# A change to a kernel

A Trainium2 kernel in raw Bass. Each change is traced through the code before it is run; then its result is given, and at the end why.

## The inputs

From the reference program:

~~~python
D_MODEL = 2048
BATCH = 1
SEQ = 256
DEPTH = 2
DEC_BATCH = 1
DEC_SEQ = 64
PAST_LEN = 256
CHUNK = 64
N_A = (DEPTH + 1) // 2
N_C = DEPTH // 2
EPS = 1e-6
RET_HEADS = 8
RET_DK = 128
RET_DV = 128
RET_WIDTH = RET_HEADS * RET_DV
POOL_WINDOWS = (2, 4, 8, 16)
POOL_GROUPS = 4
POOL_WIDTH = D_MODEL // 2
POOL_GROUP_DIM = POOL_WIDTH // POOL_GROUPS
POOL_BUF = max(POOL_WINDOWS) - 1
IN_A = 2 * RET_HEADS * RET_DK + 2 * RET_WIDTH + POOL_WIDTH
ML_HEADS = 8
ML_DK = 128
ML_DV = 256
ML_QK = ML_HEADS * ML_DK
ML_V = ML_HEADS * ML_DV
ML_CONV = 4
IN_C = 2 * ML_QK + 2 * ML_V + 2 * ML_HEADS
D_FF = 5632
FFN_CONV = 3
kernel_name = 'streaming_retention_pool_mlstm_convffn'
_drawn_inputs = setup_inputs
def setup_inputs(seed: int = 0) -> dict:
    key = jax.random.key(seed)
    ks = iter(jax.random.split(key, 40))
    nrm = lambda shape, scale: scale * jax.random.normal(next(ks), shape, jnp.float32)
    return {
        'x_prompt': nrm((BATCH, SEQ, D_MODEL), 1.0),
        'x_sample': nrm((DEC_BATCH, DEC_SEQ, D_MODEL), 1.0),
        'state_ret': nrm((N_A, DEC_BATCH, RET_HEADS, RET_DK, RET_DV), 0.3),
        'cache_pool': nrm((N_A, DEC_BATCH, POOL_BUF, POOL_WIDTH), 1.0),
        'state_mlstm_C': nrm((N_C, DEC_BATCH, ML_HEADS, ML_DK, ML_DV), 0.3),
        'state_mlstm_n': nrm((N_C, DEC_BATCH, ML_HEADS, ML_DK), 0.3),
        'state_mlstm_m': nrm((N_C, DEC_BATCH, ML_HEADS), 1.0),
        'cache_mlstm_conv': nrm((N_C, DEC_BATCH, ML_CONV - 1, 2 * ML_QK), 1.0),
        'cache_ffn_conv': nrm((DEPTH, DEC_BATCH, FFN_CONV - 1, D_FF), 1.0),
        'norm_mix': 1.0 + nrm((DEPTH, D_MODEL), 0.02),
        'norm_ffn': 1.0 + nrm((DEPTH, D_MODEL), 0.02),
        'norm_final': 1.0 + nrm((D_MODEL,), 0.02),
        'w_in_a': nrm((N_A, D_MODEL, IN_A), D_MODEL ** -0.5),
        'w_pool': nrm((N_A, POOL_GROUPS, POOL_GROUP_DIM, POOL_GROUP_DIM), POOL_GROUP_DIM ** -0.5),
        'pool_scale': 1.0 + nrm((N_A, POOL_WIDTH), 0.1),
        'w_out_a': nrm((N_A, RET_WIDTH + POOL_WIDTH, D_MODEL), (RET_WIDTH + POOL_WIDTH) ** -0.5),
        'w_in_c': nrm((N_C, D_MODEL, IN_C), D_MODEL ** -0.5),
        'conv_c_w': nrm((N_C, ML_CONV, 2 * ML_QK), 0.5),
        'conv_c_b': nrm((N_C, 2 * ML_QK), 0.01),
        'b_i': nrm((N_C, ML_HEADS), 0.1),
        'b_f': jnp.linspace(3.0, 6.0, ML_HEADS, dtype=jnp.float32)[None, :] + nrm((N_C, ML_HEADS), 0.1),
        'ml_norm': 1.0 + nrm((N_C, ML_V), 0.02),
        'w_out_c': nrm((N_C, ML_V, D_MODEL), ML_V ** -0.5),
        'w_up': nrm((DEPTH, D_MODEL, D_FF), D_MODEL ** -0.5),
        'w_gate': nrm((DEPTH, D_MODEL, D_FF), D_MODEL ** -0.5),
        'ffn_conv_w': nrm((DEPTH, FFN_CONV, D_FF), 0.6),
        'ffn_conv_b': nrm((DEPTH, D_FF), 0.01),
        'w_down': nrm((DEPTH, D_FF, D_MODEL), D_FF ** -0.5),
    }
def setup_inputs(seed=0):
    import zlib
    import numpy as np
    out = dict(_drawn_inputs(seed))
    spreads = {}
    factors = {'norm_final': 2.91, 'ml_norm': 7.11, 'ffn_conv_b': 7.157}
    for name, (base, spread) in spreads.items():
        noise = np.random.default_rng([zlib.crc32(name.encode()), seed]).standard_normal(out[name].shape)
        drawn = base * np.exp(spread * noise) if base else spread * noise
        out[name] = __import__('jax').numpy.asarray(drawn.astype(out[name].dtype))
    for name, factor in factors.items():
        out[name] = (out[name] * factor).astype(out[name].dtype)
    return out
~~~

## The kernel

This version passes the check below. Parts that the changes do not touch are left out, as marked.

~~~python
from contextlib import ExitStack, contextmanager
import numpy as np
import concourse.bass as bass
from concourse import mybir
F32 = mybir.dt.float32
F32R = mybir.dt.float32r
ALU = mybir.AluOpType
ACT = mybir.ActivationFunctionType
P = 128
D_MODEL, SEQ, DEC_SEQ, PAST_LEN = 2048, 256, 64, 256
T = SEQ + DEC_SEQ
HEADS, DK = 8, 128
RET_DV, ML_DV = 128, 256
POOL_WIDTH, POOL_GROUPS, POOL_BUF = 1024, 4, 15
ML_CONV, FFN_CONV = 4, 3
D_FF, EPS = 5632, 1e-6
KT = D_MODEL // P
FT = D_FF // P
BLOCKS = (16, 16, 12)
RING = 4
UK, UM = 4, 2
UW = UK * UM * P
WIDE_LO = 512 - T
AHEAD = RING - 1
U_HEADS = 0
# ... lines 26 to 29 left out
U_ML = U_FFN0 + FFN_UNITS
U_GATES = U_ML + 4
GATE_UNITS = 2
# ... lines 33 to 48 left out
        self.at, self.width = {}, 0
    def add(self, name, width):
        self.at[name] = (self.width, width)
# ... lines 52 to 61 left out
CON = Layout()
# ... lines 63 to 66 left out
class Count:
    def __init__(self, sem):
        self.sem, self.base, self.n, self.i, self.per = sem, 0, 0, None, 0
    def inc(self, ins):
        ins.then_inc(self.sem, 1)
        self.n += 1
    def value(self):
        known = self.base + self.n
        return known if self.i is None else self.i * self.per + known
# ... lines 76 to 88 left out
    def __init__(self, first, i=None, per=0):
        assert per % RING == 0
        self.first, self.i, self.per = first, i, per
# ... lines 92 to 102 left out
def trunk_kernel(nc, x_in, weights, w_pool_in, cols_in, consts_in, ret_tables_in, ret_state_in, ml_state_in,
                 y_out, ret_out, pool_out, c_out, m_out, conv_out, ffn_out, m_scratch):
    with ExitStack() as ctx:
# ... lines 106 to 115 left out
        rt = sb("rt", T)
        sq_sum, sq_one = sb("sq_sum", T), sb("sq_one", T)
        std = sb("std", T)
# ... lines 119 to 122 left out
        HALF = T // 2
# ... lines 124 to 177 left out
        GW = GE - 2
        g_ext = piece(2 * GE, restart=True)
        g_conv, g_act = piece(2 * GW), piece(2 * GW)
        up = piece(2 * T)
        low_both = piece(4 * T)
        low_gate, low_up = low_both[:, 0:2 * T], low_both[:, 2 * T:4 * T]
        left, left_t = piece(4 * P), piece(4 * P)
# ... lines 185 to 194 stand in the diff
        def turned_block(turned, s, f):
            return turned[f * 32:(f + 1) * 32, 0:3 - s // 2, s, :]
        def token_rows(tok, s, f):
            return tok.rearrange("p (n c) -> p n c", n=3)[s * 32:(s + 1) * 32, 0:3 - s // 2, f * 32:(f + 1) * 32]
        def two(ap, width=T):
            return ap.rearrange("p (m t) -> p m t", m=2)
        def tile(ap, t):
            return ap[:, bass.ds(t * T, T)]
# ... lines 203 to 208 left out
        def highs(ap, t):
            return two(ap[:, bass.ds(t * 2 * T, 4 * T)], 2 * T)[:, :, 0:T]
        def lows(ap, t):
            return two(ap[:, bass.ds(t * 2 * T, 4 * T)], 2 * T)[:, :, T:2 * T]
        def col(name, i=0, at=0):
            return cols[:, bass.ds(i + (COL[name] + at), 1)]
        ident, ones = con[:, CON["ident"]:CON["ident"] + P], con[:, CON["ones"]:CON["ones"] + P]
        eps, eps4 = con[:, CON["eps"]:CON["eps"] + 1], con[:, CON["eps4"]:CON["eps4"] + 1]
        late = con[:, CON["late"]:CON["late"] + SEQ]
        def blocks(ap, width):
# ... lines 219 to 225 stand in the diff
            return gb[:, 2 * b:2 * b + 2, 0:T]
        def lows_of(b):
            return gb[:, 2 * b:2 * b + 2, T:T + WIDE_LO]
        left_bank = ab[:, 1, :].rearrange("p (u c) -> p u c", u=2)
        def both(ap):
            return ap.unsqueeze(1).to_broadcast([P, 2, T])
        def sems(text):
            return [sem(name) for name in text.split()]
# ... lines 234 to 236 left out
        zeros_ready, first_a_hi, first_w_hi, first_a, first_w = sems(
            "zeros_ready first_a_hi first_w_hi first_a first_w")
        mix_loaded, cols_loaded, con_loaded, w_pool_loaded, ret_table_loaded, ret_s0_loaded, c_loaded = sems(
            "mix_loaded cols_loaded con_loaded w_pool_loaded ret_table_loaded ret_s0_loaded c_loaded")
        ret_stored, c_stored, y_stored, rows_stored = sems("ret_stored c_stored y_stored rows_stored")
        hi_ready, lo_ready, unit_used, pair_taken = sems("hi_ready lo_ready unit_used pair_taken")
        a_hi_ready, a_ready, sq_done, pool_step = sems("a_hi_ready a_ready sq_done pool_step")
        norm_sum, norm_std, rt_ready = sems("norm_sum norm_std rt_ready")
        first_squares, first_sum, last_added, last_squares, z_ready, rt_half = sems(
            "first_squares first_sum last_added last_squares z_ready rt_half")
        dve_step, = sems("dve_step")
        qk_raw, qk_ready, ret_intra, v_tok_ready, ret_state, mix_ready = sems(
            "qk_raw qk_ready ret_intra v_tok_ready ret_state mix_ready")
        ret_scores, ret_summed, ret_sq_sum = sems("ret_scores ret_summed ret_sq_sum")
        v_turned, v_tok_act, k_turned, k_tok_ready, k_tok_act, gate_ready = sems(
            "v_turned v_tok_act k_turned k_tok_ready k_tok_act gate_ready")
        gate_tanh, ret_sq, ret_std, mix_hi = sems("gate_tanh ret_sq ret_std mix_hi")
        b_ready, = sems("b_ready")
        pooled_ready, pool_summed, pool_hi = sems("pooled_ready pool_summed pool_hi")
        conv_ready, up_ready, f_ready, gelu_ready, up_hi = sems("conv_ready up_ready f_ready gelu_ready up_hi")
        gates_dve, gates_act, gates_turned, gates_tok = sems(
            "gates_dve gates_act gates_turned gates_tok")
        rows_in_dram, m_loaded = sems("rows_in_dram m_loaded")
        qk_conv, qk_tanh_ready, qk_silu, late_ready, iw_ready, dw_ready, ml_intra, vm_tok_ready = sems(
            "qk_conv qk_tanh_ready qk_silu late_ready iw_ready dw_ready ml_intra vm_tok_ready")
        ml_scores, vm_turned, ml_summed, num_sq_ready, ml_state, ml_var, ml_std, ml_rs = sems(
# ... lines 263 to 270 stand in the diff
            out, f = [], 0
            for k in BLOCKS:
                down_unit, down_pair = unit0 + 4 * k, pair0 + k
                out.append((f, k, unit0, pair0, down_unit, down_pair))
                unit0, pair0, f = down_unit + KT // UM * (k // UK), down_pair + KT // UM, f + k
# ... lines 276 to 278 left out
        def _(sp):
            def load(u):
                if u.i is not None or u.first >= RING:
# ... lines 282 to 285 left out
            def loads(first, count):
                with sp.Fori(0, count // RING) as i:
                    for j in range(RING):
                        load(Unit(first + j, i, RING))
            def head_row(array, h):
                return array[bass.ds(h, 1)].rearrange("o p n -> p (o n)")
            def load_x(n, first, count):
                q = slice(first * T, (first + count) * T)
                sp.dma_start(x[:, q], x_in[:, q]).then_inc(x_loaded[n], 16)
            for k in range(UK):
                part = slice(k * UM * P, (k + 1) * UM * P)
# ... lines 297 to 324 left out
            first = U_HEADS + HEADS * 8 + 8
            loads(first, 8)
            sp.wait_ge(ret_state, HEADS)
            sp.dma_start(ret_out[HEADS - 1], s_new).then_inc(ret_stored, 16)
            loads(first + 8, U_FFN0 + 32 - first - 8)
# ... lines 330 to 335 left out
            def load_m(h):
                sp.dma_start(m_b, m_scratch[bass.ds(h, 1)].to_broadcast([P, TP])).then_inc(m_loaded, 16)
# ... lines 338 to 356 left out
            sp.wait_ge(ml_state, HEADS)
            sp.dma_start(c_out[HEADS - 1], c_new).then_inc(c_stored, 16)
            sp.dma_start(conv_out, conv_rows).then_inc(rows_stored, 16)
            sp.dma_start(m_out, g_m[0:HEADS, 0:2]).then_inc(rows_stored, 16)
# ... lines 361 to 384 stand in the diff
            def add_square(t, sem_, at):
                pool.wait_ge(pool_step, step.value())
                pool.wait_ge(sem_, at)
                pool.wait_ge(cols_loaded, 16)
                step.inc(nc.gpsimd.tensor_tensor(sq_one[:], tile(x, t), tile(x, t), ALU.mult))
                pool.wait_ge(pool_step, step.value())
                step.inc(nc.gpsimd.tensor_tensor(sq_sum[:], sq_sum[:], sq_one[:], ALU.add))
            def squares(norm, pair, pairs=KT // 2):
                if norm > 1:
                    pool.wait_ge(norm_sum, norm)
                step.inc(nc.gpsimd.memset(sq_sum[:], 0.0))
                with counted(pool, pairs, [(step, 4)]) as i:
                    for m in range(2):
                        add_square(i * 2 + m, pair_taken, i + (pair + 1))
                pool.wait_ge(pool_step, step.value())
                nc.gpsimd.tensor_copy(sq_one[:, 0:1], sq_sum[:, 0:1]).then_inc(sq_done, 1)
# ... lines 401 to 413 stand in the diff
                pe.wait_ge(lo_ready, u.number(1))
                if kg == 0 and taken is not None:
                    pe.wait_ge(pair_taken, taken)
                for m in range(outs):
                    for k in range(UK):
                        at = u.slot * UW + (k * outs + m) * P
                        hi, lo = high(act, kg * UK + k), low(act, kg * UK + k)
                        for n, (w, v) in enumerate(((w_hi, hi), (w_hi, lo), (w_lo, hi))):
# ... lines 422 to 432 left out
            def wide_quad(u, q, quads, act, taken, group, apart=False, fresh=None, out=left_bank):
                final, low_first = q == quads - 1, q % 2 == 1
# ... lines 435 to 440 left out
                def next_left():
                    if final:
# ... lines 443 to 449 left out
                def high_weights(p, ms=range(UM)):
                    if q == 0:
                        pe.wait_ge(pair_taken, taken + p)
                    for m in ms:
                        for k in range(UK):
                            at, t = u.plus(p).slot * UW + (k * UM + m) * P, (q * UK + k) * 2 * T
                            last = nc.tensor.matmul(gb[:, 2 * p + m, :], w_hi[:, at:at + P], act[:, t:t + 512],
                                                    start=q == k == 0, stop=final and low_first and k == UK - 1)
                    if low_first:
                        last.then_inc(unit_used, 1)
                def low_weights(p, ms=range(UM)):
                    pe.wait_ge(lo_ready, u.number(p + 1))
                    for m in ms:
                        for k in range(UK):
                            at, t = u.plus(p).slot * UW + (k * UM + m) * P, (q * UK + k) * 2 * T
                            last = nc.tensor.matmul(bank(p, m), w_lo[:, at:at + P], act[:, t:t + T],
                                                    start=False, stop=final and not low_first and k == UK - 1)
                    if not low_first:
                        last.then_inc(unit_used if UM - 1 in ms else last_half, 1)
                if apart and final:
# ... lines 470 to 487 left out
            def small(out, lhs, rhs, start=True, stop=True):
                return nc.tensor.matmul(out, lhs, rhs, start=start, stop=stop)
            def first_norm():
                pe.wait_ge(con_loaded, 16)
                pe.wait_ge(first_sum, 1)
                small(ab[:, 0, 0:T], ones, first_sq[:, 0:T]).then_inc(norm_sum, 1)
            def norm(k):
                pe.wait_ge(sq_done, k)
                small(ab[:, 0, 0:T], ones, sq_sum[:]).then_inc(norm_sum, 1)
            def turn(out, src, width, parts=P):
                return nc.tensor.transpose(out, src, ident[0:parts, 0:parts])
            def ret_scores_of(h):
# ... lines 500 to 502 left out
                small(ab[:, 2, SEQ + P:SC], k_pad[:, SEQ:3 * P], q_t[:, SEQ:T]).then_inc(ret_scores, 1)
# ... lines 504 to 518 left out
            def ret_square_sum(h):
                pe.wait_ge(ret_sq, h + 1)
                small(ab[:, 1, 0:T], ones, o_sq).then_inc(ret_sq_sum, 1)
# ... lines 522 to 646 left out
            def ml_scores_of(h):
# ... lines 648 to 654 left out
                small(ab[:, 2, TP:4 * P], k[:, s:s + P], q[:, s:s + P]).then_inc(ml_scores, 1)
# ... lines 656 to 663 left out
            def ml_sums(h):
# ... lines 665 to 668 left out
                small(ab[:, 0, 0:VW], sm_t[:, 0:P], v0)
                small(ab[:, 1, 0:VW], sm_t[:, P:SEQ], v0, stop=False)
                small(ab[:, 1, 0:VW], sm_t[:, SEQ:TP], v1, start=False)
                small(ab[:, 2, 0:VW], sm_t[:, TP:4 * P], v2, stop=False)
                small(ab[:, 2, 0:VW], q_iw, c_in, start=False)
                k0, k1, k2 = (kw_tok[:, n * P:(n + 1) * P] for n in range(3))
                small(ab[:, 3, 0:VW], k0, v0, stop=False)
                small(ab[:, 3, 0:VW], k1, v1, start=False)
                small(ab[:, 0, VW:VW + P], k2, v2[:, 0:P])
                small(ab[:, 1, VW:2 * VW - P], k2, v2[:, P:VW]).then_inc(ml_summed, 1)
# ... lines 679 to 685 left out
            for j in range(4):
                pe.wait_ge(a_ready, 16 + 2 * j + 2)
                unit(Unit(U_ML + j), j, 4, a, 0, PR_ML - 1)
                if j == 2:
                    norm(2)
# ... lines 691 to 721 left out
                        if j == 0:
                            ml_turn_h(i * 2 + (1 + d))
            pe.wait_ge(ml_state, HEADS)
# ... lines 725 to 740 stand in the diff
                if not u.exists:
                    return
                act.wait_ge(raw_loaded[u.slot], u.turn(16, 16))
                if u.i is not None or u.first >= RING:
                    act.wait_ge(unit_used, u.number(1 - RING))
                at = u.slot * UW
                nc.scalar.activation(w_hi[:, at:at + UW], raw[:, at:at + UW], ACT.Copy).then_inc(hi_ready, 1)
            def a_upper(p, weight, sem_, at):
                act.wait_ge(sem_, at)
                act.wait_ge(mix_loaded if weight == "mix0" else cols_loaded, 16)
                for m in range(2):
                    last = nc.scalar.activation(high(a, p * 2 + m), tile(x, p * 2 + m), ACT.Copy,
                                                scale=col(weight, p * 2, m))
                last.then_inc(a_hi_ready, 1)
            def norm(k):
                act.wait_ge(norm_sum, k + 1)
                nc.scalar.activation(std[:], ab[:, 0, 0:T], ACT.Sqrt, scale=1.0 / D_MODEL, bias=eps)\
                    .then_inc(norm_std, 1)
            def ret_gate(h):
                act.wait_ge(pair_taken, h * 2 + 2)
                nc.scalar.activation(tanh_g, z_g, ACT.Tanh, scale=0.5).then_inc(gate_tanh, 1)
            def ret_place_v(h):
                act.wait_ge(v_turned, h + 1)
                for s in (0, 2):
                    for f in range(4):
                        last = nc.scalar.activation(token_rows(v_tok, s, f), turned_block(v_blocks, s, f), ACT.Copy)
                last.then_inc(v_tok_act, 1)
            def ret_place_k(h):
                act.wait_ge(k_turned, h + 1)
                for s in (0, 2):
                    for f in range(4):
                        last = nc.scalar.activation(token_rows(k_tok, s, f), turned_block(k_blocks, s, f), ACT.Copy)
                last.then_inc(k_tok_act, 1)
            def ret_squares(h):
                act.wait_ge(ret_summed, h + 1)
                nc.scalar.activation(mix, ab[:, 3, 0:T], ACT.Copy)
                nc.scalar.activation(o_sq, ab[:, 3, 0:T], ACT.Square).then_inc(ret_sq, 1)
            def ret_std_of(h):
                act.wait_ge(ret_sq_sum, h + 1)
                nc.scalar.activation(o_std, ab[:, 1, 0:T], ACT.Sqrt, scale=4.0 / RET_DV, bias=eps4)\
                    .then_inc(ret_std, 1)
            def ret_mix(h):
                act.wait_ge(mix_ready, h + 1)
                act.wait_ge(cols_loaded, 16)
                nc.scalar.activation(high(b, h), mix, ACT.Copy).then_inc(mix_hi, 1)
# ... lines 786 to 795 left out
            def pool_upper(j):
                act.wait_ge(pool_summed, j + 1)
                for m in range(2):
                    last = nc.scalar.activation(high(b, HEADS + 2 * j + m), ab[:, 2 + m, 0:T], ACT.Copy,
                                                scale=col("pool_scale", 0, 2 * (POOL_GROUPS - 1 - j) + m))
# ... lines 801 to 856 left out
            def place_left(group, half):
                act.wait_ge(left_turned, group + 1)
                if half == 0:
                    act.wait_ge(left_added, group)
                for tokens in (2 * half, 2 * half + 1):
                    for feats in range(4):
                        last = nc.scalar.activation(left_t_blocks[feats * 32:(feats + 1) * 32, :, tokens, :],
                                                    left_blocks[tokens * 32:(tokens + 1) * 32, :, feats, :], ACT.Copy)
                last.then_inc(left_placed, 1)
            def out_groups(unit0, pair0, weight, extra, group):
# ... lines 867 to 879 left out
                a_upper(KT // UM - 2, weight, pair_taken, pair0 + KT // UM - 1)
# ... lines 881 to 884 left out
            def ffn_gelu(g):
                act.wait_ge(conv_ready, g + 1)
                nc.scalar.activation(g_act, g_conv, ACT.Gelu_apprx_tanh).then_inc(gelu_ready, 1)
            def ffn_upper(g, t):
                act.wait_ge(up_ready, g + 1)
                act.wait_ge(cols_loaded, 16)
# ... lines 891 to 897 stand in the diff
            def ffn(unit0, pair0, k_norm, g0, weight, next_weight, group):
                for n, (f, k, u0, p0, down_u, down_p) in enumerate(ffn_blocks(unit0, pair0)):
                    g = g0 + f // 2
                    for j in range(8):
                        split(Unit(u0 + AHEAD + j))
                        if j == 1 and n == 0:
                            a_upper(KT // UM - 1, weight, pair_taken, p0)
                        if j == 3 and n == 0:
                            norm(k_norm)
# ... lines 907 to 917 left out
                    quads = k // UK
                    final = n == len(BLOCKS) - 1
                    for j in range(2 * quads):
                        split(Unit(down_u + AHEAD + j))
# ... lines 922 to 927 stand in the diff
                        assert not final
                        with act.Fori(0, 3) as i:
                            for j in range(8):
# ... lines 931 to 933 left out
                    else:
                        for m in range(1, 4):
                            for j in range(2 * quads):
                                split(Unit(down_u + AHEAD + 2 * quads * m + j))
                                if j in (1, 2):
                                    done = 2 * m - 3 + j
                                    if next_weight:
                                        a_upper(done, next_weight, pair_taken, down_p + done + 1)
# ... lines 942 to 947 left out
                if next_weight:
                    a_upper(KT // UM - 2, next_weight, pair_taken, down_p + KT // UM - 1)
                else:
                    act.wait_ge(pair_taken, down_p + KT // UM - 1)
                    z_of(KT // UM - 2)
            ffn(U_FFN0, PR_FFN0, 1, 0, "ffn0", "mix1", OUT_GROUPS)
            H8 = slice(0, HEADS)
            def gates(j):
                if j == 0:
                    act.wait_ge(gates_dve, 1)
                    nc.scalar.activation(g_u[H8, :], g_e[H8, :], ACT.Exp, scale=-1.0).then_inc(gates_act, 1)
# ... lines 959 to 961 left out
                if j == 2:
                    act.wait_ge(gates_dve, 3)
                    nc.scalar.activation(g_pair[64:64 + HEADS, 0:T], g_e[H8, :], ACT.Exp, scale=-1.0)
                    nc.scalar.activation(g_rows[H8, T:T + 1], cols[H8, COL["m0"]:COL["m0"] + 1], ACT.Exp,
                                         bias=g_m[H8, 3:4]).then_inc(gates_act, 1)
                    nc.scalar.activation(g_pair[32:32 + HEADS, 0:SEQ], g_pair[H8, 0:SEQ], ACT.Exp,
                                         bias=g_m[H8, 2:3])
                    nc.scalar.activation(g_pair[32:32 + HEADS, SEQ:T], g_pair[H8, SEQ:T], ACT.Exp,
                                         bias=g_m[H8, 3:4]).then_inc(gates_act, 1)
            def qk_tanh_of(h):
                act.wait_ge(qk_conv, h + 1)
                nc.scalar.activation(two(qk_tanh, QW), qk, ACT.Tanh, scale=0.5).then_inc(qk_tanh_ready, 1)
            def ml_weights(h):
                act.wait_ge(late_ready, h + 1)
                nc.scalar.activation(iw_b, m_b[:, SEQ:T], ACT.Exp, scale=-1.0, bias=m_b[:, T + 1:T + 2])\
                    .then_inc(iw_ready, 1)
                nc.scalar.activation(dw, late_x, ACT.Exp, scale=-1.0).then_inc(dw_ready, 1)
# ... lines 979 to 981 left out
            def ml_std_of(h):
                act.wait_ge(ml_var, h + 1)
                nc.scalar.activation(m_std, m_std, ACT.Sqrt, scale=4.0).then_inc(ml_std, 1)
            def ml_h(h):
                act.wait_ge(ml_rs, h + 1)
                for n in range(3):
                    last = nc.scalar.activation(h_n[:, n * ML_DV:(n + 1) * ML_DV], ab[:, n, 0:ML_DV], ACT.Copy,
                                                scale=m_rs[:, n:n + 1])
                last.then_inc(h_ready, 1)
            def o_tanh_of(h):
                act.wait_ge(pair_taken, h * 3 + (PR_ML + 3))
                nc.scalar.activation(o_tanh, o_z, ACT.Tanh, scale=0.5).then_inc(o_tanh_ready, 1)
            def ml_upper(h):
                act.wait_ge(ml_y, h + 1)
                act.wait_ge(cols_loaded, 16)
                for m in range(2):
                    last = nc.scalar.activation(high(b, h * 2 + m), o_z[:, m * T:(m + 1) * T], ACT.Copy,
                                                scale=col("ml_norm", h * 2, m))
# ... lines 1000 to 1016 left out
            for j in range(12 + GATE_UNITS):
                split(Unit(U_ML + AHEAD + j))
                if j == 1:
                    a_upper(KT // UM - 1, "mix1", pair_taken, PR_ML)
                if j == 3:
                    norm(2)
# ... lines 1023 to 1040 left out
            with act.Fori(0, HEADS - 2) as i:
                for j in range(12):
                    split(Unit(U_ML + AHEAD + GATE_UNITS + 24 + j, i, 12))
                    ml_tail(i + 1, j)
# ... lines 1045 to 1059 stand in the diff
            V = nc.vector
            def own():
                dve.wait_ge(dve_step, step.value())
            def split(u):
# ... lines 1064 to 1067 left out
                if u.i is None and U_GATES <= u.first < U_GATES + GATE_UNITS:
# ... lines 1069 to 1080 left out
            def norm(k):
                dve.wait_ge(norm_std, k + 1)
                V.reciprocal(rt[:], std[:]).then_inc(rt_ready, 1)
                dve.wait_ge(rt_ready, k + 1)
# ... lines 1085 to 1102 left out
            def add_wide_to_x(p, b, units, taken):
                own()
                used(units)
                step.inc(V.tensor_tensor(two(tiles(x, p * 2)), banks(b), two(tiles(x, p * 2)), ALU.add))
                own()
                V.tensor_tensor(two(tiles(x, p * 2))[:, :, 0:WIDE_LO], lows_of(b),
                                two(tiles(x, p * 2))[:, :, 0:WIDE_LO], ALU.add).then_inc(pair_taken, 1)
                dve.wait_ge(pair_taken, taken)
            half = slice(0, P // 2), slice(P // 2, P)
            def ret_rotated(h, units, cos, sin):
                used(units)
                for dst, swap, m in ((q_t, q_swap, 0), (k_t, k_swap, 1)):
                    V.tensor_tensor(dst, bank(0, m), cos, ALU.mult)
                    V.tensor_tensor(swap[half[0], :], bank(0, m)[half[1], :], sin[half[1], :], ALU.mult)
# ... lines 1117 to 1128 left out
            def first_qk_scaled():
                dve.wait_ge(qk_raw, 1)
                V.tensor_tensor(q_t, q_t, rt[:], ALU.mult)
                V.tensor_tensor(k_t, k_t, rt[:], ALU.mult).then_inc(qk_ready, 1)
# ... lines 1133 to 1152 left out
            def ret_tail(h, j, stored=True):
                if j == 0:
                    used(h * 8 + 8)
                    V.tensor_tensor(v_t, bank(1, 0), rt[:], ALU.mult)
                    V.tensor_tensor(z_g, bank(1, 1), rt[:], ALU.mult).then_inc(pair_taken, 1)
# ... lines 1158 to 1249 left out
            V.memset(std[:], 0.0).then_inc(zeros_ready, 1)
# ... lines 1251 to 1372 left out
            def ffn_conv(layer, t, g):
# ... lines 1374 to 1376 left out
                for n in range(FFN_CONV):
                    for m in range(2):
# ... lines 1379 to 1382 left out
                        else:
                            if m == 0:
                                own()
                            ins = V.scalar_tensor_tensor(conv[:, m, :], ext[:, m, n:n + GW], w, conv[:, m, :],
# ... lines 1387 to 1392 left out
            def ffn_up(units, group, u):
# ... lines 1394 to 1396 left out
                V.tensor_tensor(two(up), banks(1), r, ALU.mult).then_inc(pair_taken, 1)
# ... lines 1398 to 1416 left out
            def ffn_lower(g, t):
                dve.wait_ge(up_hi, g + 1)
                V.tensor_tensor(lows(b, t), two(up), highs(b, t).bitcast(F32), ALU.subtract).then_inc(f_ready, 1)
# ... lines 1420 to 1568 left out
            def ml_qk(h, units, b):
# ... lines 1570 to 1579 left out
                for n in range(ML_CONV):
                    for m in range(2):
# ... lines 1582 to 1585 left out
                        else:
                            if m == 0:
                                own()
                            ins = V.scalar_tensor_tensor(z[:, m, :], ext[:, m, n:n + QW], w, z[:, m, :],
# ... lines 1590 to 1596 left out
            def ml_silu(h):
                dve.wait_ge(qk_conv, h + 1)
                dve.wait_ge(qk_tanh_ready, h + 1)
                V.scalar_tensor_tensor(qk, two(qk_tanh, QW), 1.0, qk, ALU.add, ALU.mult).then_inc(qk_silu, 1)
# ... lines 1601 to 1617 left out
            def ml_v(h, units, b):
                used(units)
                V.tensor_tensor(two(vm_pad, TP)[:, :, 0:T], banks(b), both(rt[:]), ALU.mult).then_inc(pair_taken, 1)
# ... lines 1621 to 1649 left out
            def ml_rs_of(h):
                dve.wait_ge(ml_std, h + 1)
                V.reciprocal(m_rs, m_std).then_inc(ml_rs, 1)
            def ml_o(h, units, b):
                used(units)
                V.tensor_tensor(two(o_z), banks(b), both(rt[:]), ALU.mult).then_inc(pair_taken, 1)
# ... lines 1656 to 1698 left out
            for j in range(12 + GATE_UNITS):
# ... lines 1700 to 1707 left out
                if j == 3:
                    norm(2)
# ... lines 1710 to 1739 left out
            with counted(dve, HEADS // 2 - 1, [(step, 16)]) as i:
                for d in range(2):
                    first = i * 24 + (U_ML + GATE_UNITS + 24 + 12 * d)
                    for j in range(12):
                        split(Unit(U_ML + AHEAD + GATE_UNITS + 24 + 12 * d + j, i, 24))
                        if j == 0:
                            ml_o(i * 2 + (1 + d), first, 1 - d)
                        ml_tail(i * 2 + (1 + d), j)
                        ml_steps(i * 2 + (2 + d), j, first, d)
# ... lines 1749 to 1754 left out
            ffn(1, U_FFN1, PR_FFN1, 3, FT // 2, "ffn1", None, 32, 2 * OUT_GROUPS + FFN_GROUPS)
            before = x[:, (KT - 4) * T:(KT - 2) * T]
            V.tensor_tensor(sq_before, before, before, ALU.mult).then_inc(squares_before, 1)
            for m in range(2):
                if m == 0:
                    dve.wait_ge(last_half, 1)
                else:
                    used(UNITS)
                step.inc(V.tensor_tensor(tile(x, KT - 2 + m), bank(1, m), tile(x, KT - 2 + m), ALU.add))
                own()
                t = x[:, (KT - 2 + m) * T:(KT - 2 + m) * T + WIDE_LO]
# ... lines 1766 to 1779 stand in the diff
    pos = np.arange(T, dtype=np.float32)
    assert PAST_LEN == SEQ
    inv = (1.0 / (np.float32(10000.0) ** np.linspace(0.0, 1.0, DK // 2, dtype=np.float32))).astype(np.float32)
# ... lines 1783 to 1785 left out
    def put(name, value, rows=P):
        at, width = CON.at[name]
        con[0:rows, at:at + width] = np.asarray(value).reshape(rows, width)
# ... lines 1789 to 1793 left out
    put("ones", np.ones((P, P)))
    put("gamma_l", np.tile(np.exp(DEC_SEQ * lg), (P, 1)))
    fix = np.stack([(2 << j) / np.minimum(np.arange(16) + 1, 2 << j) for j in range(POOL_GROUPS)])
    put("pool_fix", np.tile(fix.reshape(1, -1), (P, 1)))
    put("eps", np.full(P, EPS))
# ... lines 1799 to 1806 left out
def units_of(w):
    k, m = w.shape
    return w.reshape(k // (UK * P), UK, P, m // (UM * P), UM * P).transpose(3, 0, 2, 1, 4).reshape(-1, P, UW)
def kernel(**inputs):
# ... lines 1811 to 1815 left out
    parts = w[:, :4 * HEADS * DK].reshape(D_MODEL, 4, HEADS, DK).transpose(0, 2, 1, 3).reshape(D_MODEL, -1)
    weights[U_HEADS:U_POOL] = units_of(parts)
    weights[0:8] = weights[0:8].reshape(2, 4, P, UW).transpose(1, 0, 2, 3).reshape(8, P, UW)
    weights[U_POOL:U_OUTA] = units_of(w[:, 4 * HEADS * DK:]).reshape(POOL_GROUPS, 4, P, UW)[::-1].reshape(-1, P, UW)
    w = a["w_out_a"][0]
    turned = w[HEADS * RET_DV:].reshape(POOL_GROUPS, -1, D_MODEL)[::-1].reshape(-1, D_MODEL)
    def groups_of(v):
        return units_of(v).reshape(OUT_GROUPS, 2, 4, P, UW).transpose(0, 2, 1, 3, 4).reshape(-1, P, UW)
    weights[U_OUTA:U_FFN0] = groups_of(np.concatenate([w[:HEADS * RET_DV], turned]))
    w = a["w_in_c"][0]
    qk_w = w[:, :2 * HEADS * DK].reshape(D_MODEL, 2, HEADS, DK).transpose(0, 2, 1, 3).reshape(D_MODEL, HEADS, 2 * DK)
    v_w = w[:, 2048:4096].reshape(D_MODEL, HEADS, ML_DV)
    o_w = w[:, 4096:6144].reshape(D_MODEL, HEADS, ML_DV)
    heads_c = units_of(np.stack([qk_w, v_w, o_w], 2).reshape(D_MODEL, -1))
    weights[U_ML:U_GATES] = heads_c[:4]
    weights[U_GATES + GATE_UNITS:U_OUTC] = heads_c[4:]
    g_w = w[:, 6144:].reshape(GATE_UNITS, 2 * UK, P, 2, HEADS).transpose(0, 2, 1, 3, 4)
# ... lines 1833 to 1835 left out
    weights[U_GATES:U_GATES + GATE_UNITS] = gate_units.reshape(GATE_UNITS, P, UW)
    weights[U_OUTC:U_FFN1] = groups_of(a["w_out_c"][0])
    for layer, at in ((0, U_FFN0), (1, U_FFN1)):
        f = 0
        for k in BLOCKS:
            rows = slice(f * P, (f + k) * P)
            gate, up = (units_of(a[n][layer][:, rows]).reshape(k // 2, 4, P, UW) for n in ("w_gate", "w_up"))
            n = 4 * k
            weights[at:at + n] = np.stack([gate, up], 2).reshape(n, P, UW)
            at += n
            n = KT // UM * (k // UK)
            weights[at:at + n] = units_of(a["w_down"][layer][rows]).reshape(4, 2, k // UK, P, UW)\
                .transpose(0, 2, 1, 3, 4).reshape(n, P, UW)
            at += n
            f += k
    w_pool = a["w_pool"][0].reshape(POOL_GROUPS * 2, P, 2 * P).transpose(1, 0, 2).reshape(P, -1)
    x = np.concatenate([a["x_prompt"][0], a["x_sample"][0]])
    x = x.T.reshape(KT, P, T).transpose(1, 0, 2).reshape(P, -1)
    def features(v):
        v = v.reshape(-1, v.shape[-1])
        return v.T.reshape(-1, P, v.shape[0]).transpose(1, 0, 2)
    def by_head(v):
        return v.reshape(P, 2, HEADS, -1).transpose(0, 2, 1, 3)
    cols = np.zeros((P, COL.width), np.float32)
    def put(name, v, rows=P):
        at, width = COL.at[name]
        cols[0:rows, at:at + width] = v.reshape(rows, width)
# ... lines 1863 to 1868 left out
    put("final", features(a["norm_final"]))
# ... lines 1870 to 1886 left out
    for name, shape in (("y", (P, KT * T)), ("ret", (HEADS, P, 2 * RET_DV)), ("pool", (P, 16 * POOL_BUF)),
                        ("c", (HEADS, P, 2 * ML_DV + 2)), ("m", (HEADS, 2)), ("conv", (P, 16 * 6)),
                        ("ffn", (P, 2 * FT * 4))):
        args.append(nc.dram_tensor(f"out_{name}", shape, F32, kind="ExternalOutput").ap())
# ... lines 1891 to 1897 stand in the diff
    conv = got["out_conv"].reshape(P, HEADS, 2, 2, 3)
    ffn = got["out_ffn"].reshape(P, 2, FT, 2, 2)
    out = [y[None, :SEQ], y[None, SEQ:]]
    for g in range(2):
        out += [ret[None, None, :, :, g],
                pool[:, :, g].transpose(2, 1, 0).reshape(1, 1, POOL_BUF, POOL_WIDTH),
                c[None, None, :, :, g * (ML_DV + 1):g * (ML_DV + 1) + ML_DV],
                c[None, None, :, :, g * (ML_DV + 1) + ML_DV],
                got["out_m"][:, g].reshape(1, 1, HEADS),
                conv[:, :, :, g].transpose(3, 2, 1, 0).reshape(1, 1, 3, 2 * HEADS * DK),
                ffn[:, :, :, g].transpose(1, 3, 2, 0).reshape(2, 1, 2, D_FF)]
    return tuple(np.ascontiguousarray(v) for v in out)
~~~

## The check

Each version is built for the chip and then run in the instruction-level simulator with its race detector on. The run must end, and the outputs must be finite and agree with the reference within bounds. A version can fail by a data race, a semaphore race, a deadlock, NaN or inf, wrong values, a read of memory that it has not written, or a refusal by the build. The simulator fills memory that was never written with NaN and refuses most reads of bytes that still belong to an earlier tile. The race detector takes semaphore waits and drains, with what follows from them, as order. Queue order serves between TensorE's matmuls and transposes, except in the row-tile case below; on another engine it does not order a compute instruction's write after an earlier compute instruction's read, whatever the distance. It also counts as data races, when nothing orders them, two engines on one PSUM bank and 32-partition quadrant, reads included; two matmuls from different row tiles of one tiling mode into one bank and quadrant; and two Pool instructions in which different Q7 cores both read or both write the same 16 partitions, the cores being counted from each operand's start partition. A wait on an engine's compute instruction covers its earlier compute instructions. Most reads of SBUF or PSUM bytes last written under another tensor's name are refused, padding included.

## Change 1, to the kernel above

~~~diff
--- before.py
+++ after.py
@@ -185,10 +185,13 @@
         left_blocks, left_t_blocks = (v.rearrange("p (m b t) -> p m b t", m=4, b=4) for v in (left, left_t))
         sq_last, z = piece(2 * T), piece(KT * T)
         sq_before = low_gate
-        def y_piece(ap, half, first, last):
-            return ap[:, (half * KT + first) * HALF:(half * KT + last) * HALF]
+        QT = T // 4
+        band = g_act[:, 0:7 * 32]
+        spread = up[:, 0:4 * P]
+        def y_piece(ap, first, last):
+            return ap[:, first * T:last * T]
         def z_tile(t):
-            return z.rearrange("p (h k t) -> p h k t", h=2, k=KT)[:, :, t, :]
+            return z[:, t * T:(t + 1) * T]
         def token_blocks(at):
             return work[:, at:at + 3 * P].rearrange("p (n s a) -> p n s a", n=3, s=4)
         k_blocks, v_blocks = token_blocks(k_blocks_at), token_blocks(v_blocks_at)
@@ -219,7 +222,8 @@
             return ap.rearrange("p (n t) -> p n t", n=3)[:, :, 0:width]
         gb = ctx.enter_context(nc.psum_tensor("gb", [P, 4, 512], F32))
         ab = ctx.enter_context(nc.psum_tensor("ab", [P, 4, 512], F32))
-        rt_halves = ab[:, 3, 0:HALF], ab[:, 2, 0:HALF]
+        y_root = ab[:, 2, 0:T]
+        Y_PIECES = (0, 1, 3, 5, 7, 9, 11, 13, 15, 16)
         def bank(b, m):
             return gb[:, 2 * b + m, 0:T]
         def banks(b):
@@ -263,8 +267,8 @@
             "ml_scores vm_turned ml_summed num_sq_ready ml_state ml_var ml_std ml_rs")
         h_ready, h_turned, o_tanh_ready, ml_y, ml_y_hi, ml_b_ready = sems(
             "h_ready h_turned o_tanh_ready ml_y ml_y_hi ml_b_ready")
-        y_ready, y_ready_pool, rt_copied, last_half = sems(
-            "y_ready y_ready_pool rt_copied last_half")
+        y_ready, masks_ready, root_spread, last_half = sems(
+            "y_ready masks_ready root_spread last_half")
         gate_scaled, left_summed, left_turned, left_placed, left_added, squares_before = sems(
             "gate_scaled left_summed left_turned left_placed left_added squares_before")
         def ffn_blocks(unit0, pair0):
@@ -361,24 +365,13 @@
             loads(U_OUTC + 12, UNITS - U_OUTC - 12)
             sp.wait_ge(f_ready, FT)
             sp.dma_start(ffn_out, ffn_rows[:]).then_inc(rows_stored, 16)
-            def store_y(half, first, last):
-                sp.dma_start(y_piece(y_out, half, first, last), y_piece(z, half, first, last)).then_inc(y_stored, 16)
-            sp.wait_ge(y_ready_pool, 1)
-            store_y(0, 0, 4)
-            sp.wait_ge(y_ready, 1)
-            store_y(1, 0, 6)
-            sp.wait_ge(y_ready, 2)
-            store_y(1, 6, 11)
-            sp.wait_ge(y_ready_pool, 2)
-            store_y(0, 4, 10)
-            sp.wait_ge(y_ready, 3)
-            store_y(0, 10, 16)
-            sp.wait_ge(y_ready, 4)
-            store_y(1, 11, 16)
+            for n, (first, last) in enumerate(zip(Y_PIECES, Y_PIECES[1:])):
+                sp.wait_ge(y_ready, n + 1)
+                sp.dma_start(y_piece(y_out, first, last), y_piece(z, first, last)).then_inc(y_stored, 16)
             sp.wait_ge(ret_stored, 16 * HEADS)
             sp.wait_ge(c_stored, 16 * HEADS)
             sp.wait_ge(rows_stored, 16 * 4)
-            sp.wait_ge(y_stored, 16 * 6)
+            sp.wait_ge(y_stored, 16 * (len(Y_PIECES) - 1))
         @block.gpsimd
         def _(pool):
             step = Count(pool_step)
@@ -401,13 +394,14 @@
             squares(1, PR_OUTA)
             squares(2, PR_ML - KT // 2)
             squares(3, PR_OUTC)
+            pool.wait_ge(f_ready, FT)
+            step.inc(nc.gpsimd.memset(band, 0.0))
+            step.inc(nc.gpsimd.memset(spread, 0.0))
+            pool.wait_ge(pool_step, step.value())
+            nc.gpsimd.memset(band[:, 3 * 32:4 * 32], 1.0).then_inc(masks_ready, 1)
+            for g in range(4):
+                nc.gpsimd.memset(spread[g * 32:g * 32 + 1, g * P:(g + 1) * P], 1.0).then_inc(masks_ready, 1)
             squares(4, PR_END - KT // 2, KT // 2 - 2)
-            pool.wait_ge(z_ready, KT // UM)
-            pool.wait_ge(rt_half, 1)
-            for first, last in ((0, 4), (4, 10)):
-                y = y_piece(z, 0, first, last).rearrange("p (k t) -> p k t", k=last - first)
-                nc.gpsimd.tensor_tensor(y, y, rt[:, 0:HALF].unsqueeze(1).to_broadcast([P, last - first, HALF]),
-                                        ALU.mult).then_inc(y_ready_pool, 1)
         @block.tensor
         def _(pe):
             def unit(u, kg, groups, act, b, taken=None, outs=UM):
@@ -725,16 +719,25 @@
             out_groups(U_OUTC, PR_OUTC, OUT_GROUPS + FFN_GROUPS, (ml_b_ready, 0, 2), lambda: ml_turn_h(HEADS - 1),
                        out=ab[:, 3, :].rearrange("p (u c) -> p u c", u=2))
             ffn(U_FFN1, PR_FFN1, 3, 24, FT // 2, 2 * OUT_GROUPS + FFN_GROUPS, True)
+            def quarter_sums(squares, first=False, final=False):
+                for g in range(4):
+                    last = small(ab[:, 0, 0:QT], band[:, (3 - g) * 32:(7 - g) * 32], squares[:, g * QT:(g + 1) * QT],
+                                 start=first and g == 0, stop=final and g == 3)
+                return last
+            pe.wait_ge(masks_ready, 5)
             pe.wait_ge(sq_done, 4)
-            small(ab[:, 0, 0:T], ones, sq_sum[:], stop=False)
+            quarter_sums(sq_sum[:], first=True)
+            pe.wait_ge(squares_before, 1)
+            for n in range(2):
+                quarter_sums(sq_before[:, n * T:(n + 1) * T])
             for m in range(2):
-                if m == 0:
-                    pe.wait_ge(squares_before, 1)
-                    for n in range(2):
-                        small(ab[:, 0, 0:T], ones, sq_before[:, n * T:(n + 1) * T], start=False, stop=False)
                 pe.wait_ge(last_squares, m + 1)
-                last = small(ab[:, 0, 0:T], ones, sq_last[:, m * T:(m + 1) * T], start=False, stop=m == 1)
+                last = quarter_sums(sq_last[:, m * T:(m + 1) * T], final=m == 1)
             last.then_inc(norm_sum, 1)
+            pe.wait_ge(rt_half, 1)
+            for g in range(4):
+                last = small(y_root[:, g * QT:(g + 1) * QT], spread[:, g * P:(g + 1) * P], rt[:, 0:QT])
+            last.then_inc(root_spread, 1)
         @block.scalar
         def _(act):
             def split(u):
@@ -891,7 +894,7 @@
                 nc.scalar.activation(highs(b, t), two(up), ACT.Copy).then_inc(up_hi, 1)
             def z_of(p, ms=(0, 1)):
                 for m in ms:
-                    last = nc.scalar.activation(z_tile(p * 2 + m), two(tile(x, p * 2 + m), HALF), ACT.Copy,
+                    last = nc.scalar.activation(z_tile(p * 2 + m), tile(x, p * 2 + m), ACT.Copy,
                                                 scale=col("final", p * 2, m))
                 if 1 in ms:
                     last.then_inc(z_ready, 1)
@@ -922,6 +925,8 @@
                         if j == 2:
                             ffn_gelu(g + k // 2 - 1)
                             ffn_upper(g + k // 2 - 1, k - 2)
+                            if final and not next_weight:
+                                nc.scalar.preload_act_table(ACT.Sqrt)
                         if j == quads:
                             place_left(group, 0)
                     if quads == 4:
@@ -1045,15 +1050,14 @@
                     ml_steps(i + 2, j)
             out_groups(U_OUTC, PR_OUTC, "ffn1", lambda j: ml_tail(HEADS - 1, j), OUT_GROUPS + FFN_GROUPS)
             ffn(U_FFN1, PR_FFN1, 3, FT // 2, "ffn1", None, 2 * OUT_GROUPS + FFN_GROUPS)
-            nc.scalar.preload_act_table(ACT.Sqrt)
             for m in range(2):
                 act.wait_ge(last_added, m + 1)
                 nc.scalar.activation(sq_last[:, m * T:(m + 1) * T], tile(x, KT - 2 + m), ACT.Square)\
                     .then_inc(last_squares, 1)
                 z_of(KT // UM - 1, (m,))
-            norm(4)
-            act.wait_ge(rt_half, 1)
-            nc.scalar.activation(rt_halves[0], rt[:, 0:HALF], ACT.Copy).then_inc(rt_copied, 1)
+            act.wait_ge(norm_sum, 5)
+            nc.scalar.activation(std[:, 0:QT], ab[:, 0, 0:QT], ACT.Sqrt, scale=1.0 / D_MODEL, bias=eps)\
+                .then_inc(norm_std, 1)
         @block.vector
         def _(dve):
             step = Count(dve_step)
@@ -1766,14 +1770,11 @@
                 V.tensor_tensor(t, lows_of(1)[:, m, :], t, ALU.add).then_inc(last_added, 1)
             dve.wait_ge(norm_std, 5)
             dve.wait_ge(z_ready, KT // UM)
-            V.reciprocal(rt[:, 0:HALF], std[:, 0:HALF]).then_inc(rt_half, 1)
-            V.reciprocal(rt_halves[1], std[:, HALF:T]).then_inc(rt_half, 1)
-            dve.wait_ge(rt_half, 2)
-            for half, first, last in ((1, 0, 6), (1, 6, 11), (0, 10, 16), (1, 11, 16)):
-                if half == 0:
-                    dve.wait_ge(rt_copied, 1)
-                y = y_piece(z, half, first, last).rearrange("p (k t) -> p k t", k=last - first)
-                V.tensor_tensor(y, y, rt_halves[half].unsqueeze(1).to_broadcast([P, last - first, HALF]), ALU.mult)\
+            V.reciprocal(rt[:, 0:QT], std[:, 0:QT]).then_inc(rt_half, 1)
+            dve.wait_ge(root_spread, 1)
+            for first, last in zip(Y_PIECES, Y_PIECES[1:]):
+                y = y_piece(z, first, last).rearrange("p (k t) -> p k t", k=last - first)
+                V.tensor_tensor(y, y, y_root.unsqueeze(1).to_broadcast([P, last - first, T]), ALU.mult)\
                     .then_inc(y_ready, 1)
     return nc
 def shape_constants():
@@ -1891,7 +1892,7 @@
     args.append(nc.dram_tensor("m_scratch", (HEADS, 3 * P), F32, kind="Internal").ap())
     trunk_kernel(nc, *args)
     got = run_bass_kernel_spmd(nc, [arrays], core_ids=[0]).results[0]
-    y = got["out_y"].reshape(P, 2, KT, T // 2).transpose(1, 3, 2, 0).reshape(T, D_MODEL)
+    y = got["out_y"].reshape(P, KT, T).transpose(2, 1, 0).reshape(T, D_MODEL)
     ret = got["out_ret"].reshape(HEADS, P, 2, RET_DV)
     pool = got["out_pool"].reshape(P, 8, 2, POOL_BUF)
     c = got["out_c"]
~~~

### Trace

1. Hunks in order.
- Layout: new `QT` = 80, `band` = `g_act[:, 0:224]`, `spread` = `up[:, 0:512]`; `y_piece` and `z_tile` become contiguous in T = 320.
- PSUM: `rt_halves` replaced by `y_root` = `ab[:, 2, 0:T]`; `Y_PIECES` gives 9 pieces.
- Semaphores: `y_ready_pool`, `rt_copied` out; `masks_ready`, `root_spread` in.
- SP: 9 stores on `y_ready` 1..9, final wait `y_stored` 144.
- Pool: after `f_ready >= FT`, memsets of `band` and `spread`; the Pool y multiplies go.
- PE: `quarter_sums` into `ab[:, 0, 0:80]`; four matmuls into `y_root`.
- ACT: `z_of` contiguous; the Sqrt preload moves into `ffn`; final Sqrt on 80 columns.
- DVE: one reciprocal on 80 columns; 9 multiplies by `y_root`.
- Host: new reshape of `out_y`.

2. Values of `quarter_sums`. `band` is 1.0 in columns 96..127. For g = 0 the slice is 96..223, ones at local columns 0..31; g = 1 takes 64..191, ones at 32..63; g = 3 takes 0..127, ones at 96..127. Output partitions 32g..32g+31 thus receive the sum for tokens 80g..80g+79, the others receive zero. All 20 matmuls write 128 partitions by 80 columns of bank `ab` 0; only the first has `start`, so the rest accumulate. The sum is complete.

3. Values of the spread. `spread[:, g*P:(g+1)*P]` is 1.0 on row 32g only, so `y_root[p, 80g + t]` = `rt[32g, t]`. Each of the four matmuls has `start=True` in bank 2; the Trainium skill, "PSUM — Partial Sum Buffer", states that this clears bits and leaves data, and nothing accumulates here. `rt[:, 0:80]` is written on all 128 partitions with finite values, so zero weights give zero. The multiply has one PSUM input. `y[p, k*T + t]` matches the host `reshape(P, KT, T).transpose(2, 1, 0)`.

4. Counts. `masks_ready`: 1 + 4 = 5, PE waits 5. `norm_sum`: `first_norm`, three `norm` calls and the final group give 5, the value the removed `norm(4)` waited for. `y_ready` 1..9 against 9 SP waits, `y_stored` 9 x 16 = 144. `rt_half` has one increment and one wait; so has `root_spread`. `z_ready` 8 is still waited on by DVE before the multiplies. Every wait can be met.

5. Is `f_ready >= FT` the end of the use of `up` and `g_act`? `ffn_lower` handles a pair of tiles, so 22 increments a layer and 44 = FT after the second layer; SP already uses the same value before storing `ffn_out`. The last `ffn_lower` reads `two(up)` and itself increments `f_ready`. It waited `up_hi`, which covers the ACT read of `up` and the earlier ACT write of `g_act` in `ffn_gelu`. The DVE product that reads `g_act` must precede `up_ready`; those lines are left out, and an earlier DVE instruction is covered by the wait on the later one. `up` and `g_act` are separate pieces from `low_gate`, `left`, `sq_last` and `z`, laid out after the same restart. Users of `up` or `g_act` in the down phase are not printed. On the printed lines the cross-engine order holds.

6. PSUM banks at the tail. Bank `ab` 0: PE finishes, `norm_sum` 5, ACT reads. Bank `ab` 2: PE writes after `rt_half`, which follows all earlier DVE work and, through `norm_std` 5, all earlier ACT reads; DVE reads after `root_spread`, attached to the last matmul. ACT has no later PSUM access. The write of `rt` by DVE follows its own earlier readers as before. No collision.

7. Neighbours on the Pool queue. The sequence is:
- a: `memset(band, 0.0)`, partitions 0..127, bytes of `g_act`;
- b: `memset(spread, 0.0)`, partitions 0..127, bytes of `up`;
- `wait_ge(pool_step, ...)`, which orders a and b before the rest;
- c: `memset(band[:, 96:128], 1.0)`, start partition 0, 128 partitions;
- d0: `spread[0:1, 0:128]`; d1: `spread[32:33, 128:256]`; d2: `spread[64:65, 256:384]`; d3: `spread[96:97, 384:512]`;
- e: in `squares(4, ...)`, `memset(sq_sum[:], 0.0)`, 128 partitions, behind `wait_ge(norm_sum, 4)` only.
No wait on `pool_step` or `masks_ready` stands between c, d0..d3 and e. The write of 1.0 over zeros is ordered by the `pool_step` wait, so the same-byte hazards are closed.

8. Do different Q7 cores write the same 16 partitions in unordered instructions? The check counts cores from each operand's start partition. In a and b both start at 0, so core k writes partitions 16k..16k+15 in both; no conflict. In c, partitions 32..47 belong to core 2. In d1 the operand starts at partition 32, so it counts as core 0 writing into partitions 32..47. c and d1 are both writes, by cores 2 and 0, to the same 16-partition group, with only queue order between them. The same holds for d2 (core 0 against core 4 of c, partitions 64..79) and d3 (core 0 against core 6, partitions 96..111). d0 is core 0 in both and is clean. The rule as the check states it speaks of partitions, not of bytes, so the fact that `band` and `spread` are disjoint in columns does not close it. The Trainium skill, "GPSIMD Engine Reference", warns that consecutive Pool instructions are no barrier between cores: a core starts the next instruction while others still write the previous one.

9. The pair d1 and e repeats the pattern: e writes partitions 32..47 with core 2. `norm_sum` 4 was incremented by PE at the start of the second `ffn`, long before the memsets, and so carries no order on d1..d3. The first `pool_step` wait after them is inside `add_square`, after e. All printed Pool instructions of the passing kernel start at partition 0, so this change brings the first offset Pool operand in view.

10. Legality. Starts 0, 32, 64, 96 with one partition are quadrant-aligned and in SBUF, which Pool may write. `band` and `spread` are slices of the work buffer used as matmul weights of 128 x 128; the dtype line of `piece` is left out, but `sq_before` and `sq_last` from the same buffer already pair with fp32 `ones`. `band` needs 224 columns of 2 x `GW`; `spread` needs 512 of 640. The moved preload touches no memory; a later function outside the set would get its own load. No new space is allocated.

11. Weighing. Values, counts, banks and cross-engine waits close. The open fault is on Pool: c against d1, then d2 and d3, then e, unordered writes by different cores into the same 16 partitions, present on every schedule and met during the last down projection, before any tail matmul. The doubt is whether the detector also asks for overlapping bytes; the stated rule does not. The forecast is a data race reported at the single-partition memsets of `spread`.

Verdict before the run: it fails with a data race (chance of passing: 14 in 100).

### Result

The version failed with a data race.

~~~text
RaceCondition: Serialization hazard (Pool instruction with Q7 core 2 writing SBUF partitions 32-47 then Pool instruction with Q7 core 0 writing SBUF partitions 32-47): the earlier instruction is Pool instruction #117 and engine Pool is only synchronized with Pool instructions through #116 when the current instruction issues; two Q7 cores both reading, or both writing, the same 16 SBUF partitions at the same time can corrupt data and hang the Pool engine (seen on trn2 hardware). Make the Pool engine wait for the earlier instruction's completion before it issues the current one.
Earlier instruction:
I-807 :  PL Memset wait:S[pool_step]>=101 out=[dt.float32@work_set+1388:[[11240, 128], [1, 32]]] mode=Const constant=1065353216  update:S[masks_ready]++1
Current instruction:
I-809 :  PL Memset out=[dt.float32@work_set+361744:[[11240, 1], [1, 128]]] mode=Const constant=1065353216  update:S[masks_ready]++1
~~~

## Trying a fix

Steps 8 and 9 found this. Earlier #117, I-807, core 2, is c; current I-809, core 0, is d1; the engine is synchronized through #116. Waits on `masks_ready` are needed after c, for d1..d3, and before `squares(4, ...)`, for e.

~~~diff
--- before.py
+++ after.py
@@ -400,6 +400,8 @@
             pool.wait_ge(pool_step, step.value())
             nc.gpsimd.memset(band[:, 3 * 32:4 * 32], 1.0).then_inc(masks_ready, 1)
+            pool.wait_ge(masks_ready, 1)
             for g in range(4):
                 nc.gpsimd.memset(spread[g * 32:g * 32 + 1, g * P:(g + 1) * P], 1.0).then_inc(masks_ready, 1)
+            pool.wait_ge(masks_ready, 5)
             squares(4, PR_END - KT // 2, KT // 2 - 2)
         @block.tensor
~~~

The wait for 1 completes c before the four row memsets, which touch separate 16-partition groups. The wait for 5 completes them before e. Both counts come from earlier Pool instructions, so neither wait can deadlock, and the four later increments follow the first wait. PE still waits for 5. The remaining risk is a hidden fault in the tail: use of `up` or `g_act` on lines left out, or the new PSUM reads. Chance of passing: 87 in 100.

The patched version passed the check.

The run confirms that both waits together close the reported race and that no other fault shows in the simulator; the version was not run on a chip. The patch cures the fault with completion waits and keeps the change. It gives up the overlap of the `band` memset with the `spread` memsets, and of those with `memset(sq_sum[:], 0.0)`. Neither wait was run alone, so the need for the second wait rests on step 9.

## Why change 1 failed

The rule that decides comes from the check and the message: two Pool instructions in which different cores, counted from each operand's start partition, both read or both write the same 16 partitions need a completion wait or an explicit drain between them, even in disjoint columns. The printed Pool instructions of the passing kernel all start at partition 0, so no group changes core there. The message says the pattern can corrupt data and hang Pool on trn2; the chip effect here is not run.

The trace in hindsight. Steps 7 and 8 decided it, and they hold: the first found no wait after c, the second named c against d1. The result settles the doubt of step 11: the detector does not ask for overlapping bytes. The fault of step 9, d1..d3 against e, was not reached in the first run; in the patched version `pool.wait_ge(masks_ready, 5)` orders that pair. Step 5 is wrong to say that the users of `up` or `g_act` in the down phase are not printed: the diff shows `ffn_gelu(g + k // 2 - 1)` and `ffn_upper(g + k // 2 - 1, k - 2)` there on ACT. They come before the last `ffn_lower`, which waits for `up_hi`, so the Pool wait for `f_ready` covers them. Steps 5 and 10 rested partly on left-out lines, as did the `z_ready`, `norm_sum` and `rt` claims of steps 4 and 6; the patch leaves those lines alone, and the patched version passes in the simulator.

To carry over. When a change brings Pool instructions whose operands start at different partitions near each other, number the Q7 cores from each operand's start partition and compare with the neighbouring Pool instructions. Where different cores both read or both write the same 16 partitions, look for a completion wait or an explicit drain between the two, even if the columns are disjoint.
